# A change to a kernel

A Trainium2 kernel in raw Bass. Each change is traced through the code before it is run; then its result is given, and at the end why.

## The inputs

From the reference program:

~~~python
D_MODEL = 2048
BATCH = 1
SEQ = 256
DEPTH = 1
HEAD_DIM = 64
MIX_WIDTH = D_MODEL
SWA_WIDTH = 3 * MIX_WIDTH // 8
SWA_HEADS = SWA_WIDTH // HEAD_DIM
SWA_KV_HEADS = SWA_HEADS // 3
SWA_GROUP = SWA_HEADS // SWA_KV_HEADS
WINDOW = 128
SWA_BLOCK = 128
REL_BUCKETS = 32
REL_MAX_DIST = 128
GLA_WIDTH = 3 * MIX_WIDTH // 8
GLA_HEADS = 4
GLA_DV = GLA_WIDTH // GLA_HEADS
GLA_DK = GLA_DV // 2
GLA_LOWRANK = 16
GLA_CHUNK = 64
GATE_NORMALIZER = 16.0
GATE_LOG_MIN = -1.0
SB_WIDTH = MIX_WIDTH - SWA_WIDTH - GLA_WIDTH
SB_HEADS = SB_WIDTH // HEAD_DIM
SB_BLOCK = 128
D_FF = 4 * D_MODEL
RMS_EPS = 1e-6
NEG_INF = -1e30
PROJ_SIZES = (
    SWA_WIDTH, SWA_KV_HEADS * HEAD_DIM, SWA_KV_HEADS * HEAD_DIM,
    GLA_HEADS * GLA_DK, GLA_HEADS * GLA_DK, GLA_WIDTH, GLA_WIDTH, GLA_LOWRANK,
    SB_WIDTH, SB_WIDTH, SB_WIDTH,
)
PROJ_WIDTH = sum(PROJ_SIZES)
HEAD_DIM_2 = 128
N_Q_HEADS = 8
N_KV_HEADS = 2
GQA_GROUP = N_Q_HEADS // N_KV_HEADS
ATTN_WIDTH = N_Q_HEADS * HEAD_DIM_2
def setup_inputs(seed=0):
    out = dict(first_inputs(seed))
    for name, value in second_inputs(seed + 1).items():
        if name != "x":
            out[name + "_2"] = value
    return out
def setup_inputs(seed=0):
    import zlib
    import numpy as np
    out = dict(_drawn_inputs(seed))
    spreads = {}
    factors = {'swa_sinks': 4.109,
     'gla_gate_b': 4.218,
     'gla_norm': 3.739,
     'sb_out_norm': 2.838,
     'rel_bias_table_2': 8.0,
     'b_ada_2': 2.762,
     'pre_norm_g_2': 8.0,
     'post_norm_g_2': 8.0,
     'attn_sink_2': 8.0,
     'pool_scale_2': 8.0,
     'b_merge_2': 39.248,
     'swa_out_norm': 2.961}
    for name, (base, spread) in spreads.items():
        noise = np.random.default_rng([zlib.crc32(name.encode()), seed]).standard_normal(out[name].shape)
        drawn = base * np.exp(spread * noise) if base else spread * noise
        out[name] = __import__('jax').numpy.asarray(drawn.astype(out[name].dtype))
    for name, factor in factors.items():
        out[name] = (out[name] * factor).astype(out[name].dtype)
    return out
~~~

## The kernel

This version passes the check below. Parts that the changes do not touch are left out, as marked.

~~~python
import math
from contextlib import ExitStack
import numpy as np
import concourse.bass as bass
from concourse import mybir
from concourse.alu_op_type import AluOpType as ALU
P = 128
D_MODEL = 2048
TOK = 256
NT = TOK // P
KC = D_MODEL // P
NW = 512
D_FF = 4 * D_MODEL
EPS = 1e-6
NEG = -1e30
HD = 64
SWA_HEADS, SWA_KV, SWA_GROUP, SWA_W = 12, 4, 3, 768
GLA_HEADS, GLA_DK, GLA_DV, GLA_RANK, GLA_CHUNK = 4, 96, 192, 16, 64
SB_HEADS, SB_W = 8, 512
Q_HEADS2, KV_HEADS2, HD2 = 8, 2, 128
POOL_SIZES = (2, 4, 8, 16)
PGW = 256
PAD = max(POOL_SIZES) // 2
BUCKETS = 32
WINDOW = 128
TAB = 512
BUCKET_ROWS = BUCKETS + 1
RAW, SPLIT, AHEAD = 8, 4, 3
SUB = 2
WARM_UP = (2, 3, 4)
ADA_W = 3 * D_MODEL // 4
GRP = 32
FOLD = slice(32, 32 + GRP)
ADA_ROWS = 3 * D_MODEL // P
V_MIX, V_MLP, V_PRE, V_GAIN, V_C, V_POOL, V_FIN, V_MER, V_COLS = 0, 16, 32, 48, 64, 80, 88, 104, 136
C_ID, C_TRI, C_REV, C_SUFFIX, C_STRICT, C_NEG, C_ONES, C_CHUNK = range(8)
# ... lines 37 to 42 left out
    mats = [a == b, (a <= b) & same, (a > b) & same, a >= b, a < b,
            np.where(a < b, 0.0, NEG), np.ones((P, P)), chunk]
    mats = np.stack([np.asarray(m, np.float32) for m in mats], 1)
    def buckets(n, exact, span):
        f = np.float32
        ratio = np.log(np.maximum(n, 1).astype(f) / f(exact)).astype(f) / f(math.log(WINDOW / exact))
        large = exact + (ratio * f(span - exact)).astype(np.int32)
        return np.where(n < exact, n, np.minimum(large, span - 1))
# ... lines 51 to 54 left out
    both = np.where(-dist > 0, half, 0) + buckets(np.abs(dist), half // 2, half)
    both = np.where(np.abs(dist) <= WINDOW, both, BUCKETS)
# ... lines 57 to 65 left out
SWA_END = SWA_W + 2 * SWA_KV * HD
BLR_AT = SWA_END + 2 * GLA_HEADS * GLA_DK + 2 * GLA_HEADS * GLA_DV
SB_AT = BLR_AT + GLA_RANK
TAIL_AT = SWA_END + 4 * NW
ALL = tuple(range(KC // SUB))
IN_COLS = [(0, NW), (NW, NW), (2 * NW, SWA_END - 2 * NW),
# ... lines 72 to 75 left out
O_BANK = [2, 3, 0, 1]
IN2_TURNED = [2, 4, 4, 4, 4, 4, 4, 4, 4]
def straight_subs():
    def block(w, col, n, pairs, lhs, bank, first=True, last=True, turned=0):
        return [(w, P * SUB * p, col, n, lhs, SUB * p, bank, first and k == 0, last and k == len(pairs) - 1, turned)
                for k, p in enumerate(pairs)]
# ... lines 82 to 98 left out
STRAIGHT = straight_subs()
QUARTERS = 4
ADA_OPS = [0, 2, 4, 6, 7, 9, 11, 13, 14, 16, 18, 20, 21, 23, 25, 27, 28, 30, 32, 34, 35, 37, 39, 41, 42, 44, 46, 48,
           49, 51, 53, 55]
ADA_LOADS = [5 + 7 * _v // 2 for _v in range(16)]
MLP_SUBS, MERGE_SUBS = 8 * len(ALL), 3 * len(ALL)
PHASE = {}
# ... lines 106 to 111 left out
SUBS = _at
OUT_AT = 8 * len(IN_COLS)
HALVED = 28
SWA_PAIRS = [(0, 3), (1, 4), (2, 5), (6, 9), (7, 10), (8, 11), (12, 13), (14, 15)]
SWA_ORDER = [(0, 3, 1, 4, 2, 5), (6, 9, 7, 10, 8, 11), (0, 3, 1, 4, 2, 5, 6, 9, 7, 10, 8, 11)]
SB_ORDER = (0, 2, 1, 3)
STAGES = []
def stage(phase, slot, name, P=0, A=0, D=0, G=0):
    STAGES.append((phase, slot, name, dict(P=P, A=A, D=D, G=G)))
# ... lines 121 to 152 left out
stage("P1", 59, "sb_Q1", D=2)
stage("P1", 60, "in6", A=1)
stage("P1", 62, "sb_S1", P=1, D=2)
stage("P1", 64, "sb_W1", A=1)
stage("P1", 64, "in7", A=1)
stage("P1", 65, "sb_V1", P=1, D=1)
stage("P1", 66, "gla_A", P=1, A=1)
stage("P1", 66, "sb_N", A=2, G=2)
stage("P1", 68, "gla_B", P=1, A=3)
stage("P1", 69, "sb_M", D=1)
stage("P1", 70, "gla_K", D=2)
stage("P1", 71, "in8", A=1)
stage("P1", 72, "gla_C", P=1, A=1)
stage("P1", 74, "gla_D", D=1)
stage("P1", 75, "swa_N", A=2, G=2)
stage("P1", 77, "gla_E", P=1, A=1, D=1)
stage("P1", 78, "swa_M", D=1)
stage("P1", 79, "gla_F", P=1, D=1)
stage("P1", 79, "in9", A=1)
stage("P1", 81, "gla_G01", P=1, D=2)
stage("P1", 83, "gla_G2", P=1, D=1)
stage("P1", 86, "mix_T0", P=4, A=4, D=4)
stage("P1", 87, "in10", A=1)
stage("P1", 88, "mix_T1", P=1, A=1, D=1)
stage("P1", 89, "gla_O", P=1, A=1, G=2)
stage("P1", 90, "gla_R", A=1)
# ... lines 179 to 241 left out
    for phase, (_, _, turns) in PHASE.items():
# ... lines 243 to 254 left out
BASE, TURN, BY_SLOT = counts()
assert [s[:2] for s in STAGES] == sorted([s[:2] for s in STAGES]), "stages in the order of their slots"
def step(e, name, k, turn=None):
    phase, before_, steps = BASE[name]
    assert 0 <= k <= steps[e], (e, name, k)
    n = before_[e] + k
    return n if turn is None else turn * TURN[phase][e] + n
def done(e, name, turn=None):
    return step(e, name, BASE[name][2][e], turn)
def program(nc, t, out):
    f32, f32r = mybir.dt.float32, mybir.dt.float32r
    ACT = mybir.ActivationFunctionType
    AX = mybir.AxisListType
    ctx = ExitStack()
    with ctx:
        def sem(name):
            return ctx.enter_context(nc.semaphore(name))
        KB = 1024
        base = (nc.sbuf_base + 31) // 32 * 32
        room = nc.sbuf_usable_end - base
        ctx.enter_context(nc.sbuf_tensor("fence", [P, room // 4 - 16], f32))
        def put(name, at, shape, dt=f32):
            size = (4 * int(np.prod(shape[1:])) + 31) // 32 * 32
            assert at + size <= room - 64, (name, at, size, room)
            return nc.alloc_sbuf_tensor_at(name, shape, dt, offset=base + at), at + size
        raw, at = put("raw", 0, [P, RAW, SUB, NW])
        w_hi, at = put("w_hi", at, [P, SPLIT, SUB, NW], f32r)
        w_lo, at = put("w_lo", at, [P, SPLIT, SUB, NW], f32r)
        x, at = put("x_res", at, [P, NT, D_MODEL])
        X_AT = at
        x_pair, at = put("X_pair", at, [P, KC, 2, TOK], f32r)
        x_hi, x_lo = x_pair[:, :, 0, :], x_pair[:, :, 1, :]
        mats, at = put("mats", at, [P, 8, P])
        vecs, at = put("vecs_sb", at, [P, V_COLS])
        stat, at = put("stat", at, [P, 96])
        small, at = put("small", at, [P, 96])
        half, at = put("minus_half", at, [P, 8])
        cs, at = put("c_silu", at, [P, KC])
        ada_v, at = put("ada_v", at, [P, 2, KC])
        pre_g, at = put("pre_gain", at, [P, KC])
        sinks, at = put("sinks", at, [P, SWA_HEADS + Q_HEADS2])
        nsinks, at = put("nsinks", at, [P, SWA_HEADS + Q_HEADS2])
        AR = at
        Y_AT = (room - 64 - 32 * KB) // 32 * 32
        y_pair, _ = put("Y_pair", Y_AT, [P, KC, 2, TOK], f32r)
        y_hi, y_lo = y_pair[:, :, 0, :], y_pair[:, :, 1, :]
        swa, at = put("swa", AR, [P, NT, SWA_END])
        sbp, at = put("sbp", at, [P, NT, 3 * SB_W])
        gla, at = put("gla", at, [P, NT, SB_AT - SWA_END])
        M1_AT = at
        bias1, at = put("bias1", M1_AT, [P, SWA_HEADS, TOK])
        HT_AT = at
        heads_T, _ = put("heads_T", HT_AT, [P, 8, TOK])
        at = HT_AT + 16 * KB
        PR_AT = at
        probs, at = put("probs", PR_AT, [P, 1536])
        probs_T, at = put("probs_T", at, [P, 1536])
        soft, at = put("soft", at, [P, 1536])
        assert at <= room - 64, (at, room)
        onehot, _ = put("onehot_sb", PR_AT, [BUCKET_ROWS, 2, TAB])
        rel, _ = put("rel_sb", PR_AT + 4 * KB, [BUCKET_ROWS, SWA_HEADS + Q_HEADS2])
        tab, _ = put("tab_sb", PR_AT + 8 * KB, [SWA_HEADS, 2, TAB])
        GW = GLA_HEADS * GLA_DK
        GV = GLA_HEADS * GLA_DV
        lg, at = put("log_gate", M1_AT, [P, NT, GW])
        e_dec, at = put("e_dec", at, [P, NT, GW])
        e_inv, at = put("e_inv", at, [P, NT, GW])
        e_end, at = put("e_end", at, [P, NT, GW])
        assert at <= HT_AT
        qd_T, at = put("qd_T", HT_AT, [GLA_DK, NT, GLA_HEADS, P])
        ki_T, at = put("ki_T", at, [GLA_DK, NT, GLA_HEADS, P])
        sc_T, at = put("sc_T", at, [P, NT, GLA_HEADS, P])
        blr_T, at = put("blr_T", at, [GLA_RANK + 1, TOK])
        gw, at = put("gw_sb", at, [GLA_RANK + 1, GW])
        dec, at = put("decay", at, [GLA_DK, GLA_HEADS, 2 * NT])
        assert at <= PR_AT
        state, at = put("state", PR_AT, [GLA_DK, 3, GLA_HEADS, GLA_DV])
        k_inv, at = put("k_inv", PR_AT + 9 * KB, [P, NT, GW])
        ada_w, at = put("ada_w", AR, [P, 2, ADA_W])
        hid, at = put("hid", at, [P, NT, NW])
        x_nf, at = put("x_nf", at, [P, NT, NW])
        norm_f, at = put("norm_f", at, [P, D_MODEL])
        acc, at = put("ada_acc", at, [P, ADA_W])
        acc_T, at = put("ada_acc_T", at, [P, ADA_W])
        at = max(at, AR + 48 * KB)
        ada_sum, at = put("ada_sum", at, [P, QUARTERS * ADA_W // GRP])
        gate_T, _ = put("gate_T", at, [KC, P])
        b_ada, at = put("b_ada", at, [ADA_ROWS, P])
        post, at = put("post_gain", at, [KC, P])
        gate_v, at = put("gate_v", at, [P, KC])
        row, at = put("gate_row", at, [P, D_MODEL])
        assert at <= Y_AT, (at, Y_AT)
        y_n, _ = put("y_n", X_AT, [P, NT, D_MODEL])
        tmp_T, _ = put("tmp_T", X_AT + 16 * KB, [P, 4, NW])
# ... lines 349 to 352 left out
        w_grp, _ = put("w_grp", X_AT + 16 * KB, [P, 4, 2, PGW])
        assert at2 <= X_AT + 32 * KB
        ya, at = put("ya", AR, [P, Q_HEADS2, TOK])
        v2, at = put("v2", at, [P, NT, KV_HEADS2 * P])
        probs2_T, at = put("probs2_T", AR + 12 * KB, [P, 4, 2, P])
        ga, at = put("ga", at, [P, 8, TOK])
        yp, _ = put("yp", at, [P, 8, TOK])
        u, at = put("u", at, [P, 8, PAD + TOK + PAD])
        gp, at = put("gp", at, [P, 8, TOK])
        sums, at = put("window_sums", at, [P, 2, 2, PAD + TOK + PAD])
        assert at <= AR + 48 * KB
        pool_edge, _ = put("pool_edge", AR + 10 * KB, [P, 4, 2, PAD])
        sig, at = put("sig", AR, [P, 2, 4, TOK])
        br, _ = put("br", at, [P, 4, TOK])
        m_hi, at = put("M_hi", AR + 16 * KB, [P, KC, TOK], f32r)
        m_lo, at = put("M_lo", at, [P, KC, TOK], f32r)
        o_sb, _ = put("o_sb", AR, [P, NT, D_MODEL])
        sq, _ = put("sq", X_AT, [P, NT, NW])
        G = ctx.enter_context(nc.psum_tensor("G", [P, 2, NT, NW], f32))
        S = ctx.enter_context(nc.psum_tensor("S", [P, 4, NW], f32))
        gate_row = nc.dram_tensor("gate_scratch", (KC, P), f32, kind="Internal").ap()
        scratch = nc.dram_tensor("bias_scratch", (SWA_HEADS + Q_HEADS2, TAB), f32, kind="Internal").ap()
        ident = mats[:, C_ID, :]
        OPER = {"X": (x_hi, x_lo), "Y": (y_hi, y_lo), "M": (m_hi, m_lo)}
        PAIR = {"X": x_pair, "Y": y_pair}
        def token_bank(bank, tt):
            return G[:, bank, tt, :] if bank < 2 else S[:, 2 * (bank - 2) + tt, :]
        def turn_bank(name, k):
            return G[:, 1, k, :] if name == "res_T3" else S[:, k % 4, :]
        S_BANKS = [S[:, k, :] for k in range(4)]
        G_BANKS = [G[:, k // 2, k % 2, :] for k in range(4)]
# ... lines 384 to 387 left out
        pe_side, act_side, dve_side, pool_side = (sem(n) for n in ("pe_side", "act_side", "dve_side", "pool_side"))
        SIDE = dict(P=pe_side, A=act_side, D=dve_side, G=pool_side)
# ... lines 390 to 400 left out
        def enter(eng, name, turn=None):
            phase, before_, _ = BASE[name]
            for e in "PADG":
                if before_[e]:
                    n = before_[e]
                    eng.wait_ge(SIDE[e], n if turn is None else turn * TURN[phase][e] + n)
        def walk(eng, main, stages, ahead, first, unrolled=()):
            for phase, (at0, n, turns) in PHASE.items():
# ... lines 409 to 431 left out
        def count(s, loop, k=0):
            return s + k if loop is None else loop[0] * loop[1] + s + k
        def swa_head(h):
            p, up = next((p, h == pair[1]) for p, pair in enumerate(SWA_PAIRS) if h in pair)
            return heads_T[HD * up:HD * (up + 1), p, :]
        def moved_heads(b, to, from_):
            low, high = (to[:, 6 * HD * k:6 * HD * (k + 1)].rearrange("p (n u d) -> p u n d", u=2, d=HD) for k in range(2))
            heads = from_.rearrange("p (h d) -> p h d", d=HD)
            if b == 0:
                return [(low, heads[:, 0:6, :].rearrange("p (u n) d -> p u n d", u=2)), (high[:, 0, 0:2, :], heads[:, 6:8, :])]
            return [(high[:, 0, 2, :], heads[:, 0, :]), (high[:, 1, :, :], heads[:, 1:4, :]),
                    (to[:, SWA_W:SWA_W + SWA_KV * HD], from_[:, NW - SWA_KV * HD:])]
        def x_chunks(name):
            k = int(name[-1])
            return list(range(4 * k, 4 * k + 4))
        def mix_chunks(name):
            return {"0": [0, 1, 2, 3, 4, 5, 12, 13], "1": [14, 15], "2": list(range(6, 12))}[name[-1]]
        def last_chunks(name):
            k = int(name[-1])
            return list(range(8)) if k == 0 else [2 * k + 6, 2 * k + 7]
        def chunked(tile):
            return tile[:, :, :].rearrange("p a (c q) -> p (a c) q", q=TOK)
        right = x_nf[:, :, :].rearrange("p a (c q) -> p (a c) q", q=TOK)
        def halves_of(four, k):
            banks = S[:, :, :] if four is S else G[:, :, :, :].rearrange("p a b q -> p (a b) q")
            return banks[:, :, TOK * k:TOK * (k + 1)]
        block = ctx.enter_context(nc.Block())
        def width(s):
            a0, n0, _ = PHASE["P1"]
            return STRAIGHT["P1"][s][3] if s < a0 + n0 else NW
        @block.sync
        def _(sp):
            def load(s, loop, w, row0, col, n):
                if s >= RAW:
                    sp.wait_ge(lo_ready, count(s, loop, 1 - RAW))
                k = s % RAW
                sp.dma_start(raw[:, k, :, 0:n], w[row0:row0 + P * SUB, col].rearrange("(c p) n -> p c n", p=P)
                             ).then_inc(raw_in[k], 16)
            def load_dyn(s, loop, w, row0, col):
                sp.wait_ge(lo_ready, count(s, loop, 1 - RAW))
                k = s % RAW
                sp.dma_start(raw[:, k, :, :], w[row0, col].rearrange("(c p) n -> p c n", p=P)
                             ).then_inc(raw_in[k], 16)
            def load_x(k):
                sp.dma_start(x[:, :, NW * k:NW * (k + 1)], t["x"][:, NW * k:NW * (k + 1)]
                             .rearrange("(t p) n -> p t n", p=P)).then_inc(x_in[k], 16)
            def straight(phase):
                at0 = PHASE[phase][0]
                for s, (w, row0, col, n, *_r) in enumerate(STRAIGHT[phase]):
                    if phase == "P1" and s in (1, 3, 5):
                        load_x((s + 1) // 2)
                    load(at0 + s, None, t[w], row0, slice(col, col + n), n)
            sp.dma_start(mats[:, C_ID, :], t["mats"][:, C_ID, :]).then_inc(ident_in, 16)
            load_x(0)
            sp.dma_start(vecs[:, :], t["vecs"]).then_inc(vecs_in, 16)
# ... lines 487 to 520 left out
        def _(pe):
            def swap(out_, in_):
                return nc.tensor.transpose(out_, in_, ident)
# ... lines 524 to 555 left out
            def gemm_pair(s, loop, slot, lhs, c0, banks, first, last):
                pe.wait_ge(lo_ready, count(s, loop, 1))
                both = PAIR[lhs]
                for c in range(SUB):
                    for j, bank in enumerate(banks):
                        cut = slice(P * j, P * (j + 1))
                        nc.tensor.matmul(bank, w_hi[:, s % SPLIT, c, cut],
                                         both[:, c0 + c, :, :].rearrange("p a q -> p (a q)"),
                                         start=first and c == 0, stop=False, skip_group_check=True)
                        ins = nc.tensor.matmul(bank[:, 0:TOK], w_lo[:, s % SPLIT, c, cut], both[:, c0 + c, 0, :],
                                               start=False, stop=last and c == SUB - 1, skip_group_check=True)
                ins.then_inc(used, 1)
            def warm_up(n):
                for _ in range(n):
                    nc.tensor.matmul(S[:, 3, :], soft[:, 0:P], soft[:, 0:NW], start=True, stop=True)
            waits = {}
            def need(phase, s, e, value):
                waits.setdefault((phase, s), []).append((SIDE[e], value))
# ... lines 574 to 661 left out
            def fold(out_, c0, n):
                nc.tensor.matmul(out_, b_ada[:, :], mats[0:ADA_ROWS, C_ID, c0:c0 + n], start=True, stop=False,
                                 skip_group_check=True)
                sums = ada_sum[:, 4 * c0:4 * (c0 + n)].rearrange("p (c q) -> p q c", q=P // GRP)
                for q in range(P // GRP):
                    ins = nc.tensor.matmul(out_[GRP * q:GRP * (q + 1), :], mats[:, C_CHUNK, FOLD], sums[:, q, :],
                                           start=False, stop=True, skip_group_check=True)
                ins.then_inc(pe_side, 1)
            def cols(tile, at=0):
                return lambda c: (lambda tt: tile[:, tt, P * (c - at):P * (c - at + 1)])
            def stages(name, i):
# ... lines 673 to 688 left out
                if name.startswith("h2_T"):
                    return turn_chunks(name, cols(y_n), last_chunks(name))
                if name == "mod":
                    pe.wait_ge(b_ada_in, 16)
                    pe.wait_ge(const_in, 48)
                    pe.wait_ge(dve_side, step("D", "down2", 2, QUARTERS - 1))
                    fold(G[:, 0, 0, 0:2 * KC], 0, 2 * KC)
                    for _ in range(WARM_UP[2]):
                        nc.tensor.matmul(G[:, 0, 1, :], mats[:, C_ONES, :], norm_f[:, 0:NW], start=True, stop=True)
                    return
                if name == "sb_T0":
                    pe.wait_ge(dve_side, step("D", "swa_L2", 1))
                else:
                    enter(pe, name, i)
                if name == "bias_tab":
                    pe.wait_ge(table_in, 48)
                    nc.tensor.matmul(S[0:SWA_HEADS, 0, :], rel[:, 0:SWA_HEADS], onehot[:, 0, :], start=True, stop=True)
                    nc.tensor.matmul(S[0:Q_HEADS2, 1, :], rel[:, SWA_HEADS:], onehot[:, 1, :],
                                     start=True, stop=True).then_inc(pe_side, 1)
                elif name == "swa_T":
                    for p in range(len(SWA_PAIRS)):
                        for tt in range(NT):
                            ins = swap(S[:, p // 2, TOK * (p % 2) + P * tt:TOK * (p % 2) + P * (tt + 1)],
                                       swa[:, tt, P * p:P * (p + 1)])
                    ins.then_inc(pe_side, 1)
# ... lines 714 to 786 left out
                    at_ = BLR_AT - SWA_END
                    for tt in range(NT):
                        ins = swap(S[0:GLA_RANK, 0, P * tt:P * (tt + 1)], gla[:, tt, at_:at_ + GLA_RANK])
                    ins.then_inc(pe_side, 1)
                elif name == "gla_B":
                    pe.wait_ge(gate_w_in, 32)
                    for tt in range(NT):
                        ins = nc.tensor.matmul(S[:, 1 + tt, 0:GW], blr_T[:, P * tt:P * (tt + 1)], gw[:, :],
                                               start=True, stop=True)
                    ins.then_inc(pe_side, 1)
                elif name == "gla_C":
                    for tt in range(NT):
                        nc.tensor.matmul(S[:, tt, 0:GW], mats[:, C_TRI, :], lg[:, tt, :], start=True, stop=True)
                        nc.tensor.matmul(S[:, 2 + tt, 0:GW], mats[:, C_REV, :], lg[:, tt, :], start=True, stop=True)
                    for h in range(GLA_HEADS):
                        for tt in range(NT):
                            c_ = GW + 4 * h + 2 * tt
                            ins = nc.tensor.matmul(S[0:GLA_DK, 0, c_:c_ + 2], lg[:, tt, GLA_DK * h:GLA_DK * (h + 1)],
                                                   mats[:, C_CHUNK, 0:2], start=True, stop=True)
                    ins.then_inc(pe_side, 1)
                elif name == "gla_E":
                    for tt in range(NT):
                        for h in range(GLA_HEADS):
                            swap(S[0:GLA_DK, tt, P * h:P * (h + 1)], gla[:, tt, GLA_DK * h:GLA_DK * (h + 1)])
                            ins = swap(S[0:GLA_DK, 2 + tt, P * h:P * (h + 1)], k_inv[:, tt, GLA_DK * h:GLA_DK * (h + 1)])
                    ins.then_inc(pe_side, 1)
# ... lines 813 to 880 left out
        def _(act):
            def main(s, loop, slot, *_r):
                k = s % RAW
                n = width(s)
                v = 16 * (s // RAW + 1)
                act.wait_ge(raw_in[k], v if loop is None else loop[0] * (16 * loop[1] // RAW) + v)
                if s >= SPLIT:
                    act.wait_ge(used, count(s, loop, 1 - SPLIT))
                nc.scalar.activation(w_hi[:, s % SPLIT, :, 0:n], raw[:, k, :, 0:n], ACT.Copy).then_inc(hi_ready, 1)
            def halves(name, dst, chunks, i=None, gain=None):
                enter(act, name, i)
                if name == "x_T0":
                    act.wait_ge(vecs_in, 16)
                for k in range(len(chunks) // 2):
                    act.wait_ge(pe_side, step("P", name, k + 1, i))
                    c = chunks[2 * k]
                    if name in ("mix_T0", "mix_T1"):
                        act.wait_ge(used, OUT_AT - len(ALL) + c // SUB + 1)
                    src = turn_bank(name, k).rearrange("p (c q) -> p c q", c=2)
                    if gain is None:
                        nc.scalar.activation(dst[:, c:c + 2, :], src, ACT.Copy).then_inc(act_side, 1)
                    else:
                        for d in range(2):
                            ins = nc.scalar.activation(dst[:, c + d, :], src[:, d, :], ACT.Copy,
                                                       scale=vecs[:, gain + c + d:gain + c + d + 1])
                        ins.then_inc(act_side, 1)
            def mean_square(name, tile, n, col):
                flat = S[:, :, :].rearrange("p a b -> p (a b)")
                for tt in range(NT):
                    if tt:
                        act.wait_ge(act_side, step("A", name, tt))
                    nc.scalar.activation(flat[:, 0:n], tile(tt), ACT.Square, scale=n ** -0.5,
                                         accum_out=stat[:, col + tt:col + tt + 1]).then_inc(act_side, 1)
            def stages(name, i):
                if not BASE[name][2]["A"]:
                    return
                if name.startswith("x_T"):
                    return halves(name, x_hi, x_chunks(name), gain=V_MIX)
                if name.startswith("mix_T"):
                    return halves(name, x_hi, mix_chunks(name), gain=V_GAIN)
# ... lines 921 to 941 left out
                elif name == "bias_tab":
                    act.wait_ge(pe_side, done("P", name))
                    nc.scalar.activation(tab[:, 0, :], S[0:SWA_HEADS, 0, :], ACT.Copy)
                    nc.scalar.activation(tab[0:Q_HEADS2, 1, :], S[0:Q_HEADS2, 1, :], ACT.Copy).then_inc(act_side, 1)
                elif name[:3] == "inb":
                    b = int(name[3:])
# ... lines 948 to 962 left out
                elif name[:2] == "in":
                    b = int(name[2:])
                    act.wait_ge(used, 8 * (b + 1))
                    act.wait_ge(pool_side, done("G", "x_stat"))
                    col, n = IN_COLS[b]
                    dst, a = (swa, 0) if col < SWA_END else (sbp, SB_AT) if col >= SB_AT else (gla, SWA_END)
# ... lines 969 to 973 left out
                elif name == "swa_T":
                    act.wait_ge(pe_side, done("P", name))
                    nc.scalar.activation(heads_T[:, 0:4, :], S[:, 0:2, :].rearrange("p a (h q) -> p (a h) q", h=2),
                                         ACT.Copy).then_inc(act_side, 1)
                elif name in ("sb_T0", "sb_T1"):
                    act.wait_ge(pe_side, done("P", name))
                    p = 4 * int(name[-1])
                    nc.scalar.activation(heads_T[:, p:p + 2, :], S[:, 0, :].rearrange("p (h q) -> p h q", h=2),
                                         ACT.Copy).then_inc(act_side, 1)
                elif name[:5] == "swa_E":
                    g = int(name[-1])
# ... lines 985 to 992 left out
                elif name[:5] == "swa_S":
                    act.wait_ge(pe_side, done("P", name))
                    nc.scalar.activation(probs_T[:, 0:1024], S[:, 0:2, :].rearrange("p a b -> p (a b)"),
                                         ACT.Copy).then_inc(act_side, 1)
                elif name == "swa_N":
                    mean_square(name, lambda tt: swa[:, tt, 0:SWA_W], SWA_W, 4)
                elif name == "sb_N":
                    mean_square(name, lambda tt: sbp[:, tt, 0:SB_W], SB_W, 8)
                elif name[:4] == "sb_Z":
                    act.wait_ge(pe_side, done("P", name))
                    for dst, f in ((probs, ACT.Copy), (probs_T, ACT.Abs)):
                        nc.scalar.activation(dst[:, 0:2 * NW], S[:, 0:2, :].rearrange("p a b -> p (a b)"), f, scale=HD ** -0.5)
                        nc.scalar.activation(dst[:, 2 * NW:3 * NW].rearrange("p (a b) -> p a b", a=2), S[:, 2:4, 0:TOK], f,
                                             scale=HD ** -0.5).then_inc(act_side, 1)
                elif name[:4] == "sb_P":
                    nc.scalar.activation(probs_T[:, :], probs_T[:, :], ACT.Exp, scale=-1.0).then_inc(act_side, 1)
                    act.wait_ge(act_side, step("A", name, 1))
                    nc.scalar.activation(soft[:, :], probs_T[:, :], ACT.Ln, bias=1.0).then_inc(act_side, 1)
                elif name[:4] == "sb_W":
                    nc.scalar.activation(probs_T[:, :], probs[:, :], ACT.Exp).then_inc(act_side, 1)
                elif name == "gla_A":
                    act.wait_ge(pe_side, done("P", name))
                    nc.scalar.activation(blr_T[0:GLA_RANK, :], S[0:GLA_RANK, 0, 0:TOK], ACT.Copy).then_inc(act_side, 1)
                elif name == "gla_B":
                    act.wait_ge(pe_side, done("P", name))
                    nc.scalar.activation(e_dec[:, :, :], S[:, 1:3, 0:GW], ACT.Abs).then_inc(act_side, 1)
                    act.wait_ge(act_side, step("A", name, 1))
                    nc.scalar.activation(e_inv[:, :, :], e_dec[:, :, :], ACT.Exp, scale=-1.0).then_inc(act_side, 1)
                    act.wait_ge(act_side, step("A", name, 2))
                    nc.scalar.activation(e_end[:, :, :], e_inv[:, :, :], ACT.Ln, bias=1.0).then_inc(act_side, 1)
                elif name == "gla_C":
# ... lines 1024 to 1029 left out
                elif name == "gla_E":
                    act.wait_ge(pe_side, done("P", name))
                    nc.scalar.activation(qd_T[:, :, :, :], S[0:GLA_DK, 0:2, :].rearrange("p t (h q) -> p t h q", h=4),
                                         ACT.Copy).then_inc(act_side, 1)
                elif name == "gla_O":
                    act.wait_ge(pe_side, done("P", name))
# ... lines 1036 to 1049 left out
                elif name[:2] == "up":
                    b = int(name[2:])
                    act.wait_ge(used, count(PHASE["P2"][0], (i, MLP_SUBS), 8 * (b + 1)))
                    nc.scalar.activation(right[:, :, :], halves_of((S, G)[b % 2], 1), ACT.Copy).then_inc(act_side, 1)
                elif name[:3] == "hid":
                    b = int(name[3:])
                    act.wait_ge(dve_side, done("D", f"up{b}", i))
                    nc.scalar.activation(x_hi[:, 4 * b:4 * b + 4, :], chunked(hid), ACT.Copy).then_inc(act_side, 1)
                elif name[:4] == "down":
                    n = int(name[4:])
# ... lines 1060 to 1078 left out
                elif name[:5] == "win_S":
                    act.wait_ge(pe_side, done("P", name))
                    nc.scalar.activation(probs2_T[:, 0:2, :, :], S[:, 0, :].rearrange("p (h k q) -> p h k q", h=2, k=2),
                                         ACT.Copy).then_inc(act_side, 1)
                elif name == "pool_W":
                    act.wait_ge(pe_side, done("P", name))
                    nc.scalar.activation(yp[:, 0:4, :], S[:, 0:2, :].rearrange("p a (c q) -> p (a c) q", q=TOK),
                                         ACT.Copy).then_inc(act_side, 1)
                elif name[:2] in ("ya", "yp"):
                    n, c = int(name[-1]), 8 * (name[1] == "p")
                    act.wait_ge(dve_side, step("D", name, 1))
                    nc.scalar.activation(x_hi[:, c + 4 * n:c + 4 * n + 4, :], (yp if c else ya)[:, 4 * n:4 * n + 4, :],
                                         ACT.Copy).then_inc(act_side, 1)
                elif name in ("gate_a", "gate_p"):
                    k = 0 if name == "gate_a" else 1
# ... lines 1094 to 1106 left out
                elif name == "fin_1":
                    act.wait_ge(pool_side, done("G", "o3_1"))
                    nc.scalar.activation(o_sb[:, 1, 0:NW], o_sb[:, 1, 0:NW], ACT.Copy, scale=stat[:, 59:60]).then_inc(act_side, 1)
                elif name[0] == "o":
                    n = int(name[1:])
# ... lines 1112 to 1125 left out
        def _(dve):
            def main(s, loop, slot, phase=None, i=None, local=None):
                k, n = s % RAW, width(s)
                dve.wait_ge(hi_ready, count(s, loop, 1))
                nc.vector.tensor_tensor(w_lo[:, s % SPLIT, :, 0:n], raw[:, k, :, 0:n], w_hi[:, s % SPLIT, :, 0:n],
                                        ALU.subtract).then_inc(lo_ready, 1)
                if phase == "P2" and local in ADA_OPS:
                    v, hf = ADA_OPS.index(local) // 2, ADA_OPS.index(local) % 2
# ... lines 1134 to 1142 left out
            def halves(name, hi, lo, chunks, i=None, gain=None):
# ... lines 1144 to 1146 left out
                for k in range(len(chunks) // 2):
# ... lines 1148 to 1150 left out
                    if gain is None:
                        nc.vector.tensor_tensor(lo[:, c:c + 2, :], src, hi[:, c:c + 2, :],
                                                ALU.subtract).then_inc(dve_side, 1)
                    else:
                        for d in range(2):
# ... lines 1156 to 1159 left out
            def add_halves(dst, four):
                banks = four[:, :, :].rearrange("p b (h q) -> p b q h", h=2) if four is S else \
                    four[:, :, :, :].rearrange("p a b (h q) -> p (a b) q h", h=2)
                return nc.vector.tensor_reduce(dst, banks, axis=AX.X, op=ALU.add)
            def wide(ap, n):
                return ap.unsqueeze(2).broadcast_to([ap.shape[0], ap.shape[1], n])
            def softmax_max(name, parts, dst, nh, sink0, scale):
                for src, to, bias in parts:
                    ins = nc.vector.scalar_tensor_tensor(to, src, scale, bias, ALU.mult, ALU.add)
                ins.then_inc(dve_side, 1)
                dve.wait_ge(dve_side, step("D", name, 1))
                nc.vector.tensor_reduce(small[:, 0:nh], dst, axis=AX.X, op=ALU.max).then_inc(dve_side, 1)
                dve.wait_ge(dve_side, step("D", name, 2))
                nc.vector.scalar_tensor_tensor(small[:, 12:12 + nh], small[:, 0:nh], -1.0, nsinks[:, sink0:sink0 + nh],
                                               ALU.mult, ALU.min).then_inc(dve_side, 1)
                dve.wait_ge(dve_side, step("D", name, 3))
                nc.vector.tensor_tensor(small[:, 24:24 + nh], sinks[:, sink0:sink0 + nh], small[:, 12:12 + nh],
                                        ALU.add).then_inc(dve_side, 1)
            def softmax_sum(name, nh):
                first_step = 1 if name[:5] == "win_M" else 2
                nc.vector.tensor_tensor(small[:, 60:60 + nh], small[:, 36:36 + nh], small[:, 48:48 + nh],
                                        ALU.add).then_inc(dve_side, 1)
                dve.wait_ge(dve_side, step("D", name, first_step))
                nc.vector.reciprocal(small[:, 72:72 + nh], small[:, 60:60 + nh]).then_inc(dve_side, 1)
            def stages(name, i):
# ... lines 1185 to 1207 left out
                if name.startswith("h2_T"):
                    at_ = 4 if name == "h2_T0" else 0
                    enter(dve, name)
                    for k in range(len(last_chunks(name)) // 2):
# ... lines 1212 to 1216 left out
                        nc.vector.tensor_tensor(y_lo[:, c:c + 2, :], whole, y_hi[:, c:c + 2, :],
                                                ALU.subtract).then_inc(dve_side, 1)
                if name[:3] == "h2_":
                    return
# ... lines 1221 to 1267 left out
                elif name[:4] == "sb_Q":
                    nc.vector.scalar_tensor_tensor(soft[:, :], probs[:, :], 0.0, soft[:, :], ALU.max, ALU.add).then_inc(dve_side, 1)
                    dve.wait_ge(dve_side, step("D", name, 1))
                    strict = mats[:, C_STRICT, :].unsqueeze(1).broadcast_to([P, 4, P])
                    a = soft[:, 0:1024].rearrange("p (h q) -> p h q", h=4)[:, :, 0:P]
                    b = soft[:, 1024:1536].rearrange("p (h q) -> p h q", h=4)
                    nc.vector.tensor_tensor(a, a, strict, ALU.mult)
                    nc.vector.tensor_tensor(b, b, strict, ALU.mult).then_inc(dve_side, 1)
                elif name[:4] == "sb_S":
                    dve.wait_ge(pe_side, done("P", name))
                    nc.vector.tensor_tensor(probs[:, :], probs[:, :], S[:, 0:3, :].rearrange("p a b -> p (a b)"),
                                            ALU.subtract).then_inc(dve_side, 1)
                    dve.wait_ge(dve_side, step("D", name, 1))
                    neg = mats[:, C_NEG, :].unsqueeze(1).broadcast_to([P, 4, P])
                    a = probs[:, 0:1024].rearrange("p (h q) -> p h q", h=4)[:, :, 0:P]
                    b = probs[:, 1024:1536].rearrange("p (h q) -> p h q", h=4)
                    nc.vector.tensor_tensor(a, a, neg, ALU.add)
                    nc.vector.tensor_tensor(b, b, neg, ALU.add).then_inc(dve_side, 1)
                elif name[:4] == "sb_V":
                    dve.wait_ge(pe_side, done("P", name))
                    c = 4 * HD * int(name[-1])
                    nc.vector.tensor_copy(sbp[:, :, c:c + 4 * HD], S[:, 3, :].rearrange("p (t n) -> p t n", t=2)).then_inc(dve_side, 1)
                elif name == "gla_K":
                    nc.vector.scalar_tensor_tensor(lg[:, :, :], S[:, 1:3, 0:GW], 0.0, e_end[:, :, :], ALU.min, ALU.subtract
                                                   ).then_inc(dve_side, 1)
                    dve.wait_ge(dve_side, step("D", name, 1))
                    nc.vector.tensor_scalar(lg[:, :, :], lg[:, :, :], 1.0 / 16.0, -1.0, ALU.mult, ALU.max).then_inc(dve_side, 1)
                elif name == "gla_D":
                    q_, k_ = gla[:, :, 0:GW], gla[:, :, GW:2 * GW]
                    nc.vector.scalar_tensor_tensor(q_, q_, GLA_DK ** -0.5, e_dec[:, :, :], ALU.mult, ALU.mult)
                    nc.vector.tensor_tensor(k_inv[:, :, :], k_, e_inv[:, :, :], ALU.mult)
# ... lines 1299 to 1303 left out
                elif name == "gla_F":
                    dve.wait_ge(pe_side, done("P", name))
                    nc.vector.tensor_tensor(sc_T[:, :, :, :].rearrange("p t h q -> p (t h) q"),
                                            S[:, 0:2, :].rearrange("p t (h q) -> p (t h) q", h=4),
                                            mats[:, C_TRI, :].unsqueeze(1).broadcast_to([P, 8, P]), ALU.mult).then_inc(dve_side, 1)
                elif name[:5] == "gla_G":
                    n = int(name[-1])
# ... lines 1311 to 1345 left out
                elif name[:3] == "hid":
                    b = int(name[3:])
                    dve.wait_ge(act_side, done("A", name, i))
                    nc.vector.tensor_tensor(x_lo[:, 4 * b:4 * b + 4, :], chunked(hid), x_hi[:, 4 * b:4 * b + 4, :],
                                            ALU.subtract).then_inc(dve_side, 1)
                elif name == "mlp_rms":
                    nc.vector.tensor_reduce(stat[:, 40:42], stat[:, 32:40].rearrange("p (t n) -> p t n", t=2), axis=AX.X,
# ... lines 1353 to 1378 left out
                                            op=ALU.add).then_inc(dve_side, 1)
                    dve.wait_ge(dve_side, step("D", name, 1))
                    nc.vector.tensor_scalar(stat[:, 84:86], stat[:, 80:82], EPS, None, ALU.add).then_inc(dve_side, 1)
                    dve.wait_ge(dve_side, step("D", name, 2))
                    nc.vector.scalar_tensor_tensor(stat[:, 86:88], stat[:, 84:86], EPS, stat[:, 82:84],
                                                   ALU.mult, ALU.add).then_inc(dve_side, 1)
                elif name[:5] == "x_fin":
                    tt = int(name[-1])
                    nc.vector.scalar_tensor_tensor(x[:, tt, :], x[:, tt, :], stat[:, 84 + tt:85 + tt], norm_f[:, :],
                                                   ALU.mult, ALU.mult).then_inc(dve_side, 1)
                elif name == "vectors":
                    dve.wait_ge(const_in, 48)
                    nc.vector.tensor_scalar(nsinks[:, :], sinks[:, :], -1.0, None, ALU.mult)
                    nc.vector.tensor_tensor(pre_g[:, :], vecs[:, V_PRE:V_PRE + KC], vecs[:, V_FIN:V_FIN + KC],
                                            ALU.mult).then_inc(dve_side, 1)
                elif name == "gate_sum":
                    dve.wait_ge(pe_side, done("P", name))
                    nc.vector.tensor_copy(gate_v[:, :], S[:, 0, 0:KC]).then_inc(dve_side, 1)
                elif name == "gate_row":
                    dve.wait_ge(pe_side, done("P", name))
                    dve.wait_ge(post_in, 16)
                    nc.vector.tensor_tensor(gate_T[:, :], S[0:KC, 1, 0:P], post[:, :], ALU.mult).then_inc(dve_side, 1)
                elif name[:5] == "win_L":
                    g = int(name[-1])
                    dve.wait_ge(pe_side, done("P", name))
# ... lines 1404 to 1423 left out
                elif name in ("pool_0", "pool_1", "pool_2", "pool_3"):
# ... lines 1425 to 1441 left out
                    nc.vector.scalar_tensor_tensor(mid, total, 1.0 / POOL_SIZES[g], mid,
                                                   ALU.mult, ALU.subtract).then_inc(dve_side, 1)
                elif name == "pool_W":
                    dve.wait_ge(pe_side, done("P", name))
                    nc.vector.tensor_copy(yp[:, 4:8, :], S[:, 2:4, :].rearrange("p a (c q) -> p (a c) q", q=TOK)).then_inc(dve_side, 1)
                elif name[:2] in ("ya", "yp"):
# ... lines 1448 to 1457 left out
                    nc.vector.tensor_tensor(x_lo[:, c + n:c + n + 4, :], y[:, n:n + 4, :], x_hi[:, c + n:c + n + 4, :],
                                            ALU.subtract).then_inc(dve_side, 1)
                elif name in ("gate_a", "gate_p"):
                    k = 0 if name == "gate_a" else 1
# ... lines 1462 to 1498 left out
                else:
                    raise AssertionError(name)
            nc.vector.memset(soft[:, 0:NW], 0.0).then_inc(zeros_ready, 1)
            walk(dve, main, stages, AHEAD, AHEAD)
        @block.gpsimd
        def _(pool):
            def one_over_rms(name, src, dst, n, k0=0):
                nc.gpsimd.tensor_scalar(stat[:, dst:dst + n], stat[:, src:src + n], EPS, None, ALU.add).then_inc(pool_side, 1)
                pool.wait_ge(pool_side, step("G", name, k0 + 1))
                nc.gpsimd.tensor_tensor(stat[:, dst:dst + n], stat[:, dst:dst + n], half[:, 0:n], ALU.pow).then_inc(pool_side, 1)
            def load(dst, src, arrived):
                pool.dma_start(dst, src).then_inc(arrived, 16)
            def skewed(at_, heads):
                ap = scratch[:, :]
                return bass.AP(tensor=ap.tensor, offset=at_, ap=[[1, P], [TAB, heads], [1, TOK]])
# ... lines 1514 to 1528 left out
            enter(pool, "x_stat")
            pool.wait_ge(act_side, done("A", "x_stat"))
            one_over_rms("x_stat", 0, 2, 2)
            enter(pool, "gla_ones")
# ... lines 1533 to 1564 left out
            with pool.Fori(0, QUARTERS) as i:
# ... lines 1566 to 1571 left out
                nc.gpsimd.tensor_tensor(m_lo[:, bass.ds(i * 4, 4), :], sig[:, 0, :, :], m_hi[:, bass.ds(i * 4, 4), :],
                                        ALU.subtract).then_inc(pool_side, 1)
            for tt in range(NT):
                pool.wait_ge(dve_side, step("D", f"o3_{tt}", 2))
# ... lines 1576 to 1578 left out
WEIGHTS = ("w_in", "w_out", "w_mlp_in", "w_mlp_out", "w_ada_2", "w_in_2", "w_merge_2", "w_branch_attn_2",
           "w_branch_pool_2", "w_out_2", "w_pool_group_2", "gla_gate_w")
def kernel(**inputs):
# ... lines 1582 to 1584 left out
    def by_feature(v):
        return v.reshape(-1, P).T
    gains = np.concatenate([a["swa_out_norm"][0]] + [a["gla_norm"][0]] * GLA_HEADS + [a["sb_out_norm"][0]])
    mats, onehot, pool_m = constants()
# ... lines 1589 to 1598 left out
    t = {k: nc.dram_tensor(f"in_{k}", v.shape, mybir.dt.from_np(v.dtype), kind="ExternalInput").ap()
         for k, v in arrays.items()}
    out = nc.dram_tensor("out", (TOK, D_MODEL), mybir.dt.float32, kind="ExternalOutput").ap()
# ... lines 1602 to 1605 left out
~~~

## The check

Each version is built for the chip and then run in the instruction-level simulator with its race detector on. The run must end, and the outputs must be finite and agree with the reference within bounds. A version can fail by a data race, a semaphore race, a deadlock, NaN or inf, wrong values, a read of memory that it has not written, or a refusal by the build. The simulator fills memory that was never written with NaN and refuses most reads of bytes that still belong to an earlier tile.

## Change 1, to the kernel above

~~~diff
--- before.py
+++ after.py
@@ -162,8 +162,9 @@
 stage("P1", 69, "sb_M", D=1)
 stage("P1", 70, "gla_K", D=2)
 stage("P1", 71, "in8", A=1)
-stage("P1", 72, "gla_C", P=1, A=1)
-stage("P1", 74, "gla_D", D=1)
+stage("P1", 71, "gla_H", A=1, D=1)
+stage("P1", 73, "gla_C", P=1, A=1)
+stage("P1", 75, "gla_D", D=1)
 stage("P1", 75, "swa_N", A=2, G=2)
 stage("P1", 77, "gla_E", P=1, A=1, D=1)
 stage("P1", 78, "swa_M", D=1)
@@ -310,6 +311,7 @@
         probs, at = put("probs", PR_AT, [P, 1536])
         probs_T, at = put("probs_T", at, [P, 1536])
         soft, at = put("soft", at, [P, 1536])
+        sum_m, at = put("sum_mats", at, [P, 2, P], f32r)
         assert at <= room - 64, (at, room)
         onehot, _ = put("onehot_sb", PR_AT, [BUCKET_ROWS, 2, TAB])
         rel, _ = put("rel_sb", PR_AT + 4 * KB, [BUCKET_ROWS, SWA_HEADS + Q_HEADS2])
@@ -317,7 +319,9 @@
         GW = GLA_HEADS * GLA_DK
         GV = GLA_HEADS * GLA_DV
         lg, at = put("log_gate", M1_AT, [P, NT, GW])
+        lg_hi, _ = put("log_gate_hi", at, [P, NT, GW], f32r)
         e_dec, at = put("e_dec", at, [P, NT, GW])
+        lg_lo, _ = put("log_gate_lo", at, [P, NT, GW], f32r)
         e_inv, at = put("e_inv", at, [P, NT, GW])
         e_end, at = put("e_end", at, [P, NT, GW])
         assert at <= HT_AT
@@ -698,6 +702,8 @@
                     return
                 if name == "sb_T0":
                     pe.wait_ge(dve_side, step("D", "swa_L2", 1))
+                elif name == "gla_E":
+                    pe.wait_ge(dve_side, done("D", "gla_D"))
                 else:
                     enter(pe, name, i)
                 if name == "bias_tab":
@@ -796,8 +802,10 @@
                     ins.then_inc(pe_side, 1)
                 elif name == "gla_C":
                     for tt in range(NT):
-                        nc.tensor.matmul(S[:, tt, 0:GW], mats[:, C_TRI, :], lg[:, tt, :], start=True, stop=True)
-                        nc.tensor.matmul(S[:, 2 + tt, 0:GW], mats[:, C_REV, :], lg[:, tt, :], start=True, stop=True)
+                        for m in range(2):
+                            for half_ in (lg_hi, lg_lo):
+                                nc.tensor.matmul(S[:, 2 * m + tt, 0:GW], sum_m[:, m, :], half_[:, tt, :],
+                                                 start=half_ is lg_hi, stop=half_ is lg_lo, skip_group_check=True)
                     for h in range(GLA_HEADS):
                         for tt in range(NT):
                             c_ = GW + 4 * h + 2 * tt
@@ -905,7 +913,7 @@
                                                        scale=vecs[:, gain + c + d:gain + c + d + 1])
                         ins.then_inc(act_side, 1)
             def mean_square(name, tile, n, col):
-                flat = S[:, :, :].rearrange("p a b -> p (a b)")
+                flat = S[:, :, :].rearrange("p a b -> p (a b)") if name == "x_stat" else soft[:, :]
                 for tt in range(NT):
                     if tt:
                         act.wait_ge(act_side, step("A", name, tt))
@@ -1008,6 +1016,9 @@
                     nc.scalar.activation(probs_T[:, :], probs_T[:, :], ACT.Exp, scale=-1.0).then_inc(act_side, 1)
                     act.wait_ge(act_side, step("A", name, 1))
                     nc.scalar.activation(soft[:, :], probs_T[:, :], ACT.Ln, bias=1.0).then_inc(act_side, 1)
+                elif name == "gla_H":
+                    act.wait_ge(dve_side, done("D", "gla_K"))
+                    nc.scalar.activation(lg_hi[:, :, :], lg[:, :, :], ACT.Copy).then_inc(act_side, 1)
                 elif name[:4] == "sb_W":
                     nc.scalar.activation(probs_T[:, :], probs[:, :], ACT.Exp).then_inc(act_side, 1)
                 elif name == "gla_A":
@@ -1283,6 +1294,9 @@
                     b = probs[:, 1024:1536].rearrange("p (h q) -> p h q", h=4)
                     nc.vector.tensor_tensor(a, a, neg, ALU.add)
                     nc.vector.tensor_tensor(b, b, neg, ALU.add).then_inc(dve_side, 1)
+                elif name == "gla_H":
+                    dve.wait_ge(act_side, done("A", name))
+                    nc.vector.tensor_tensor(lg_lo[:, :, :], lg[:, :, :], lg_hi[:, :, :], ALU.subtract).then_inc(dve_side, 1)
                 elif name[:4] == "sb_V":
                     dve.wait_ge(pe_side, done("P", name))
                     c = 4 * HD * int(name[-1])
@@ -1388,6 +1402,7 @@
                                                    ALU.mult, ALU.mult).then_inc(dve_side, 1)
                 elif name == "vectors":
                     dve.wait_ge(const_in, 48)
+                    nc.vector.tensor_copy(sum_m[:, :, :], mats[:, C_TRI:C_REV + 1, :])
                     nc.vector.tensor_scalar(nsinks[:, :], sinks[:, :], -1.0, None, ALU.mult)
                     nc.vector.tensor_tensor(pre_g[:, :], vecs[:, V_PRE:V_PRE + KC], vecs[:, V_FIN:V_FIN + KC],
                                             ALU.mult).then_inc(dve_side, 1)
~~~

### Trace

1. The diff in order.
 - Stage table: new `gla_H` (A=1, D=1) at slot 71. `gla_C` moves 72→73 and `gla_D` 74→75.
 - `sum_m`, [P, 2, P] f32r, is placed after `soft`.
 - `lg_hi` and `lg_lo`, [P, NT, GW] f32r, are placed without advancing `at`, so each shares bytes with the tile put beside it.
 - PE `gla_E`: `enter` is replaced by one wait on `dve_side`.
 - PE `gla_C`: four fp32 matmuls become eight f32r ones into S banks 0 to 3.
 - `mean_square`: the dump goes to `soft` unless the name is `x_stat`.
 - ACT and DVE gain `gla_H` bodies. DVE `vectors` gains a copy into `sum_m`.

2. Stage order. The assertion needs sorted (phase, slot). The sequence is 69, 70, 71 (`in8`), 71 (`gla_H`), 73, 75 (`gla_D`), 75 (`swa_N`), 77, which is sorted. `gla_H` promises one A and one D increment, and each new body makes exactly one. `step` and `done` are derived from `BASE`, so later thresholds move with the table. The body of `counts` is partly left out; `step` shows the form `before_[e] + k`.

3. Space of `sum_m`. Bytes up to AR: 32768 + 16384 + 16384 + 16384 + 32768 = 114688; `mats` 4096, `vecs` 544, `stat` 384, `small` 384, `half` 32, `cs` 64, `ada_v` 128, `pre_g` 64, the sink tiles 96 + 96. AR = 120576. Then `swa` 10240, `sbp` 12288, `gla` 2·2320·4 = 18560, so M1_AT = AR+41088, HT_AT = AR+53376, PR_AT = AR+69760. `soft` ends at AR+88192 and `sum_m` at AR+89216 = 209792. The limit `room` is not printed, but the old assertion on `row` bounds it: `row` ends at AR + 49152 + 768 + 512 + 512 + 64 + 8192 = 179776, at most Y_AT = room − 64 − 32768 after rounding. So room − 64 is at least 212544, above 209792. It fits.

4. Does another tile overwrite `sum_m` between `vectors` and `gla_C`? `onehot`, `rel` and `tab` end at PR_AT+12288; `state` ends at PR_AT+9216 and `k_inv` at PR_AT+12288. `sum_m` starts at PR_AT+18432. Only `y_pair`, the last 32 KiB, covers it. That tile also covers `probs`, `probs_T` and `soft`, which are live through the stick-breaking stages at slots 59 to 66, so Y data cannot be live there. The printed Y writer is `h2_T`, a later stage. No clobber is seen.

5. Who writes `sum_m` first? `vectors` waits `const_in` 48 and copies `mats[:, C_TRI:C_REV + 1, :]`, indices 1 and 2, shape [P, 2, P], matching. The increment sits on the third instruction of the in-order Vector queue, like that of `nsinks`. The slot of `vectors` is left out, but `softmax_max` reads `nsinks` for the window heads, whose stages precede slot 66. PE's full `enter` at `gla_C` therefore covers it. The values are 0 or 1, exact in f32r, and the writer produces f32r.

6. Aliases. `lg` is 3072 bytes at M1_AT. `lg_hi` sits at M1_AT+3072, the bytes of `e_dec`. `lg_lo` sits at M1_AT+6144, the bytes of `e_inv`. Does anything still need the old contents? In `gla_B`, `e_dec` is read by Exp (step 2) and `e_inv` by Ln (step 3). `gla_K` reads only `e_end` and S. ACT `gla_H` waits `done("D", "gla_K")`, and `gla_K` consumes the Ln result, so both reads have completed. DVE writes `lg_lo` only after `done("A", "gla_H")`. Both overwrites are ordered.

7. The other side of the alias: ACT `gla_C` and DVE `gla_D`. `gla_D` reads `e_dec` and `e_inv` as the exponentials, which ACT `gla_C` must have written. That ACT body is left out; its input is S from PE `gla_C`, whose single increment is on the last chunk-sum matmul, behind all reads of `lg_hi` and `lg_lo`. Matmuls complete in program order per the Trainium skill's TensorE page. So the rewrite follows the reads.

8. `gla_H` data flow: ACT reads `lg` after both `gla_K` steps; DVE reads `lg` and `lg_hi` after ACT's increment. The same-engine read of `lg` after DVE's own write is covered, because ACT waited on that write's semaphore. Both SBUF inputs start at partition 0.

9. Matmuls. tt=0: m=0 hi (start) and lo (stop) into bank 0, then m=1 hi, lo into bank 2; tt=1: banks 1 and 3. The destination 2m+tt matches the old 0/1 for TRI and 2/3 for REV. Each pair closes before the next `start` in its bank. The later chunk sums write S bank 0, columns 384 to 399, with `start=True`; this clears written-bits over the bank but no data (the Trainium skill, PSUM page), and nothing accumulates there afterwards. 384 columns fit a bank. hi plus lo keeps nearly fp32 precision, as `w_hi`/`w_lo` do.

10. Could slot 71 deadlock? `in8` waits `used` ≥ 72, so PE must finish sub 71, which needs DVE's `lo_ready` 72. DVE now blocks in slot 71 on ACT `gla_H`, queued behind `in8`. `walk` is partly left out, but its call gives DVE a lead of AHEAD = 3: by slot 71 its main work is at about 73 or 74, past 71. PE has no stage between `gla_B` at 68 and `gla_C` at 73, so sub 71 is free to run. ACT main 74 waits `used` ≥ 71, subs 0 to 70, also free. ACT `gla_H` needs `gla_K` from slot 70, whose DVE mains need hi values ACT has already issued. No cycle appears.

11. PE `gla_E` loses the waits on ACT and Pool. What did they protect? It writes S banks 0 to 3, read before by ACT `gla_C` and formerly dumped into by `swa_N`. DVE `gla_D` comes after `gla_C` in the table and reads its exponentials, so its completion covers ACT `gla_C`. The k_inv and scaled q inputs are `gla_D` outputs. `swa_N` no longer touches S; its Pool half touches only `stat` and `half`. `in9` is at slot 79, after. The narrow wait is sufficient.

12. `soft` as dump. `sb_N` writes columns 0 to 511 and `swa_N` 0 to 767 of 1536. Earlier users of `soft` are `sb_P1`, `sb_Q1` and the suffix matmul of `sb_S1` at slot 64; `sb_N` at 66 follows `sb_V1`, itself dependent on them. The two squares in a stage are separated by the `act_side` wait. `gla` tiles stop at PR_AT+12288, exactly where `soft` starts. `x_stat`, needing 2048 columns, keeps S. Any caller in left-out lines cannot be judged.

13. `swa_N` shares slot 75 with `gla_D`, listed after it. DVE `gla_D` depends on ACT `gla_C` at 73, so ACT at 75 waits on something already able to finish.

14. Weighing: no fault was found. The riskiest access is PE `gla_E` writing S without `enter`; it is closed by `pe.wait_ge(dve_side, done("D", "gla_D"))` together with the dump moving to `soft[:, :]`. Second is the `e_dec`/`e_inv` alias, closed by the `gla_K` wait. The forecast is a pass, with the remaining doubt in left-out `walk` and ACT lines.

Verdict before the run: it passes the check (chance of passing: 86 in 100).

### Result

The version passed the check. It also gave the right result on a Trainium2 chip.

## Why change 1 passed

A near version failed with a data race:

~~~text
PsumBankConflict: PSUM bank conflict (core 0): Activation WRITE(S) and the earlier PE WRITE(S) both use PSUM bank 4, partitions 0-31, and nothing orders them: the earlier instruction is PE instruction #1180 and engine Activation is only synchronized with PE instructions through #1137.
Prior Instruction I-2807 :  PE Matmult out=[dt.float32@S_set+384:[[2048, 96], [1, 128]]] in=[dt.float32@mats_54_set:[[1024, 128], [1, 128]], dt.float32@gla_67_set+288:[[4640, 128], [1, 96]]] start_tensor_calc=True stop_tensor_calc=True is_transpose=True tile_size=(128, 128) tile_position=(0, 0) 
[cut]
~~~

From that version to this one:

~~~diff
--- before.py
+++ after.py
@@ -914,5 +914,5 @@
                         ins.then_inc(act_side, 1)
             def mean_square(name, tile, n, col):
-                flat = S[:, :, :].rearrange("p a b -> p (a b)")
+                flat = S[:, :, :].rearrange("p a b -> p (a b)") if name == "x_stat" else soft[:, :]
                 for tt in range(NT):
                     if tt:
~~~

The easiest place to break is the narrowed PE wait for `gla_E`: `pe.wait_ge(dve_side, done("D", "gla_D"))` replaces `enter`, which also waited on the ACT count of `swa_N`. DVE `gla_D` follows ACT `gla_C`, so that wait orders ACT's reads of S before the transposes. It says nothing about `swa_N`, which comes after `gla_C` on ACT and which DVE `gla_D` never waits for. What keeps this safe is `flat = S[...] if name == "x_stat" else soft[:, :]`: the squares of `sb_N` and `swa_N` no longer write PSUM; only those of `x_stat` still do.

The near version has `flat = S[...]` for every name. Its message names a PE transpose writing `S_set+384`, 96 partitions by 128 columns, from `gla_67_set+288`. That is `swap(S[0:GLA_DK, tt, P * h:...])` with `tt` 0 and `h` 3, since 128·3 = 384 and 96·3 = 288. The Activation write is cut off in the message; likely it is the Square of `swa_N`. ACT was synchronised with PE only through #1137, the transpose is #1180. The deciding rule, stated by the message and by the Trainium skill's PSUM page, is that two engines on one bank and quadrant need an order.

The trace in hindsight. The forecast was right. Step 11 decided it, with step 12: the narrow wait suffices because `swa_N` left S, and the near version's message shows what happens when it stays there. Two details are false, and neither changes the forecast. Step 12 puts `sb_S1` at slot 64, but the table has it at slot 62, and slot 64 holds `sb_W1`; both precede `sb_N` at 66. Step 6 says that `gla_K` reads only `e_end` and S, but its second instruction also reads `lg`, which shares no bytes with `lg_hi` or `lg_lo`. The sums in step 3 recount to 120576, 209792 and 212544. Steps 2 and 10 rested on left-out `counts` and `walk`. Step 5's place for `vectors`, step 7's ACT `gla_C` body and step 12's suffix matmul reading `soft` also rested on unprinted lines. The clean run settles the deadlock doubt of step 10, and the clobber and first-write doubts about `sum_m`, in the simulator. The chip's right result was reported separately.

To carry over. When a full stage wait is narrowed to one engine's semaphore, list every stage between the two points whose engine is no longer waited for, and check that none, scratch outputs of accumulating activations included, still touches the PSUM banks written next.
